# A change to a kernel

A Trainium2 kernel in Tile for eight cores. Each change is traced through the code before it is run; then its result is given, and at the end why.

## The inputs

From the reference program:

~~~python
D_MODEL = 1024
BATCH = 1
SEQ = 512
DEPTH = 1
NSA_HEADS = 16
NSA_KV_GROUPS = 4
NSA_Q_PER_GROUP = NSA_HEADS // NSA_KV_GROUPS
NSA_HEAD_DIM = 64
CMP_BLOCK = 32
CMP_STRIDE = 16
CMP_HIDDEN = 4 * NSA_HEAD_DIM
SEL_BLOCK = 64
SEL_TOPK = 8
WINDOW = 512
Q_BLOCK = 64
SSM_D_INNER = 2 * D_MODEL
SSM_HEAD_DIM = 64
SSM_HEADS = SSM_D_INNER // SSM_HEAD_DIM
SSM_GROUPS = 4
SSM_STATE = 128
SSM_CONV = 4
SSM_CHUNK = 128
FFN_HIDDEN = 2816
FFN_CONV = 3
Q_W = NSA_HEADS * NSA_HEAD_DIM
KV_W = NSA_KV_GROUPS * NSA_HEAD_DIM
NSA_GATE_W = 3 * NSA_HEADS
SSM_BC_W = SSM_GROUPS * SSM_STATE
SSM_XBC_W = SSM_D_INNER + 2 * SSM_BC_W
IN_SIZES = (Q_W, KV_W, KV_W, KV_W, KV_W, KV_W, KV_W, NSA_GATE_W, SSM_D_INNER, SSM_XBC_W, SSM_HEADS, D_MODEL, D_MODEL)
IN_W = Q_W + 6 * KV_W + NSA_GATE_W + SSM_D_INNER + SSM_XBC_W + SSM_HEADS + 2 * D_MODEL
EPS = 1e-6
NEG_INF = -1e30
kernel_name = 'hybrid_nsa_ssd_convglu_block'
~~~

The reference program's inputs, by name, type and shape, before any split over the cores:

~~~text
x: bfloat16 [1, 512, 1024]
norm1_w: bfloat16 [1, 1024]
w_in: bfloat16 [1, 1024, 9808]
nsa_q_gain: bfloat16 [1, 64]
nsa_k_gain: bfloat16 [1, 3, 64]
cmp_pe_k: bfloat16 [1, 32, 64]
cmp_pe_v: bfloat16 [1, 32, 64]
cmp_wk1: bfloat16 [1, 2048, 256]
cmp_wk2: bfloat16 [1, 256, 64]
cmp_wv1: bfloat16 [1, 2048, 256]
cmp_wv2: bfloat16 [1, 256, 64]
ssm_conv_w: bfloat16 [1, 4, 3072]
ssm_conv_b: bfloat16 [1, 3072]
ssm_dt_bias: bfloat16 [1, 32]
ssm_a_log: bfloat16 [1, 32]
ssm_d: bfloat16 [1, 32]
ssm_norm_w: bfloat16 [1, 2048]
w_proj_a: bfloat16 [1, 1024, 1024]
w_proj_b: bfloat16 [1, 2048, 1024]
w_out: bfloat16 [1, 1024, 1024]
norm2_w: bfloat16 [1, 1024]
ffn_w_up: bfloat16 [1, 1024, 5632]
ffn_conv_w: bfloat16 [1, 3, 5632]
ffn_conv_b: bfloat16 [1, 5632]
ffn_w_down: bfloat16 [1, 2816, 1024]
~~~

## The kernel

This version passes the check below. Parts that the changes do not touch are left out, as marked.

~~~python
import numpy as np
import ml_dtypes
import concourse.bass as bass
from concourse import mybir
from concourse.kernels.custom_comms.mesh import tile_mesh_allgather_device, tile_mesh_alltoall_device
BF = mybir.dt.bfloat16
F32 = mybir.dt.float32
AF = mybir.ActivationFunctionType
ALU = mybir.AluOpType
AX = mybir.AxisListType
NEG = -1e30
EPS = 1e-6
def input_shard_spec():
    return {}
def _consts():
    bf = ml_dtypes.bfloat16
    i = np.arange(128)
    ident = np.eye(128)
    m1 = np.where(i[None, :] > i[:, None], NEG, 0.0)
    tgt = (i[:, None] > i[None, :]).astype(float)
    tle = (i[:, None] <= i[None, :]).astype(float)
    ones = np.ones((128, 128))
    bd = (i[:, None] // 64 == i[None, :] // 64).astype(float)
# ... lines 24 to 50 left out
def kernel(tc, ins, outs):
# ... lines 52 to 54 left out
    sy = nc.sync
    V, A, PE, PL = nc.vector, nc.scalar, nc.tensor, nc.gpsimd
    SET_LN = "natural_log_exp_and_others"
# ... lines 58 to 63 left out
    w_in = ins["w_in"][0]
    gates = {}
    def gated(key, out, in_):
        d = sy.dma_start(out=out, in_=in_)
        gates.setdefault(key, []).append(d)
    def open_gate(key, inst):
        for d in gates[key]:
            tc.add_manual_dep(d.ins, inst.ins.name, mybir.DependencyInfo(mybir.DependencyClass.Sync, mybir.DependencyReason.DATA))
    g_kc, g_b, g_a = "kc", "b", "a"
    def a2a(dst, src):
        tile_mesh_alltoall_device(tc, dst, src, "R p S f -> S p R f", replica_groups=G8)
# ... lines 75 to 81 stand in the diff
        pe2 = e2.enter_context(tc.tile_pool(name="e2", bufs=1, side="right", reuse_waits="tile"))
        wk = e2.enter_context(tc.tile_pool(name="wk", bufs=2, side="right", reuse_waits="tile"))
        psA = st.enter_context(tc.tile_pool(name="psA", bufs=6, space=bass.MemoryType.PSUM))
        psB = st.enter_context(tc.tile_pool(name="psB", bufs=2, space=bass.MemoryType.PSUM))
        def T(shape, dt, name):
            return sb.tile(shape, dt, name=name)
        def T1(shape, dt, name):
            return pe1.tile(shape, dt, name=name)
        def T2(shape, dt, name):
            return pe2.tile(shape, dt, name=name)
        def bank(pool=psA, tag="bk"):
            return pool.tile([128, 512], F32, name="bk", tag=tag)
        xt = T1([128, 4, 1024], BF, "xt")
        xs_ap = ins["x"][0].rearrange("(t p) d -> p t d", p=128)
        cb = T([128, 7 * 128], BF, "cb")
        A.dma_start(out=cb[:, 0:128], in_=bigd[:, 0:128])
        for t in range(4):
            (sy if t % 2 else A).dma_start(out=xt[:, t, :], in_=xs_ap[:, t, :])
        ident, m1, tgt, tle, ones, bd, cm1 = [cb[:, 128 * i:128 * i + 128] for i in range(7)]
        PM = T([128, 128], BF, "PM")
        PL.memset(PM[:], 0.0)
        R = {"n1w": 0, "kg": 8, "qg": 9, "pe": 10}
        PC = T([5, 512], BF, "PC")
        sy.dma_start(out=PM[0:8, :], in_=ins["norm1_w"][0].rearrange("(k p) -> k p", p=128))
        psp = sy.partition_id()
        par = psp & 1
        grp2 = psp & 6
        def wload(name, segs, eng=sy):
            n = sum(s[1] for s in segs)
            w = T1([128, 8, n], BF, name)
            o = 0
            for off, c in segs:
                eng.dma_start(out=w[:, :, o:o + c],
                              in_=w_in[:, bass.ds(off, c)].rearrange("(k p) c -> p k c", p=128))
                o += c
# ... lines 117 to 138 stand in the diff
            sy.dma_start(out=dtb[:, 4 * i:4 * i + 4], in_=ins[nm][0:1, bass.ds(psp * 4, 4)].broadcast_to([128, 4]))
        sy.dma_start(out=PM[8:9, :], in_=ins["nsa_k_gain"][0:1, 1:3, :].rearrange("a b d -> a (b d)"))
        for h in range(2):
# ... lines 142 to 148 stand in the diff
        QT1 = T2([96, 2, 512], BF, "QT1")
        QT2 = T2([96, 2, 512], BF, "QT2")
        sy.dma_start(out=QT1[64:96, :, :], in_=slqd[bass.ds(psp, 1), :, :, :].rearrange("a r h q -> r (a h) q"))
        slab = T([128, 2, 32], BF, "slab")
        sy.dma_start(out=slab[:].rearrange("p a b -> p (a b)"), in_=slad[bass.ds(psp, 1), :].broadcast_to([128, 64]))
        cm2 = T([32, 512], BF, "cm2")
# ... lines 155 to 160 stand in the diff
        sy.dma_start(out=PM2[0:8, :], in_=ins["norm2_w"][0].rearrange("(k p) -> k p", p=128))
        sy.dma_start(out=PM2[8:10, :], in_=ins["ssm_norm_w"][0, bass.ds(psp * 256, 256)].rearrange("(i p) -> i p", p=128))
        FW = (128, 128, 96)
        for gv in range(2):
            for i in range(3):
                sy.dma_start(out=PM2[12 + 9 * gv + 3 * i:15 + 9 * gv + 3 * i, 0:FW[i]],
                             in_=ins["ffn_conv_w"][0, :, bass.ds(psp * 352 + 2816 * gv + 128 * i, FW[i])])
            sy.dma_start(out=PM2[30 + 3 * gv:32 + 3 * gv, :],
                         in_=ins["ffn_conv_b"][0, bass.ds(psp * 352 + 2816 * gv, 256)].rearrange("(i p) -> i p", p=128))
            sy.dma_start(out=PM2[32 + 3 * gv:33 + 3 * gv, 0:96],
# ... lines 171 to 177 stand in the diff
        epsb = T([128, 1], F32, "epsb")
        PL.memset(epsb[:], EPS)
        onf = T([128, 128], F32, "onf")
        PL.memset(onf[:], 1.0)
        idf = T([128, 128], F32, "idf")
        V.tensor_copy(idf[:], ident)
        PMT = T([128, 128], F32, "PMT")
        PCT = T([128, 4, 8], F32, "PCT")
        hT = T1([128, 8, 512], BF, "hT")
        def tp(dst, src, n, cols=128):
            b = bank()
            bb = b[:, 0:64].bitcast(BF)[0:cols, 0:n]
            PE.transpose(bb, src, ident[0:n, 0:n])
            V.tensor_copy(dst, bb)
        def pc(name, i=0, n=1):
            return PMT[:, R[name] + i:R[name] + i + n]
        tp(PMT[:, 0:8], PM[0:8, :], 8)
        xb = [bank() for _ in range(4)]
        xv = [b[:].bitcast(BF).rearrange("p (k q) -> p k q", k=2) for b in xb]
# ... lines 197 to 207 stand in the diff
        dg1 = T1([128, 4, 128], F32, "dg1")
        b = bank()
        for t in range(4):
            V.tensor_scalar(dg1[:, t, :], idf[:], rs[:, t:t + 1], None, ALU.mult)
            PE.matmul(b[:, 128 * t:128 * t + 128], onf[:], dg1[:, t, :], start=True, stop=True)
        rb = T1([128, 512], F32, "rb")
# ... lines 214 to 220 stand in the diff
                V.scalar_tensor_tensor(hT[:, k, :], xv[k // 2][:, k % 2, :], pc("n1w", k), rb[:], ALU.mult, ALU.mult)
        def proj(w, c0, n=128):
            b = bank()
            for k in range(8):
                PE.matmul(b[0:n, :], w[:, k, c0:c0 + n], hT[:, k, :], start=k == 0, stop=k == 7)
            return b
        dgs = T1([128, 16, 128], BF, "dgs")
        for i in range(4):
# ... lines 229 to 235 stand in the diff
        wsrc = [(wxs, 0), (wxs, 128), (wB, 0), (wC, 0)]
        def conv(i):
            b2 = bank()
# ... lines 239 to 294 stand in the diff
        for t in range(4):
            b = bank()
            for k in range(8):
# ... lines 298 to 308 stand in the diff
        adt = T([128, 4, 4], F32, "adt")
        ah = T([128, 2, 16], BF, "ah")
        ahf = T([128, 2, 16], F32, "ahf")
        aneg = T([128, 4], F32, "aneg")
        dtbf = T([128, 12], F32, "dtbf")
        V.tensor_copy(dtbf[:], dtb[:])
# ... lines 315 to 325 stand in the diff
        V.tensor_copy(ah[:, 0, :], adf)
# ... lines 327 to 401 stand in the diff
        def ssd_state(c):
            b = bank()
            PE.matmul(b[:, 0:256], Bt[:, c, :], xdd[:, c].rearrange("p h d -> p (h d)"), start=True, stop=True)
            if c == 0:
                V.tensor_copy(prev[:, 1, :], b[:, 0:256])
            else:
                pt = wk.tile([128, 256], F32, name="pt", tag="pt")
                PL.tensor_tensor(pt[:].rearrange("p (h d) -> p h d", h=4), prev[:, c, :].rearrange("p (h d) -> p h d", h=4),
                                 ed[:, 2, c, :].unsqueeze(2).broadcast_to([128, 4, 64]), ALU.mult)
                V.tensor_tensor(prev[:, c + 1, :], pt[:], b[:, 0:256], ALU.add)
            PL.tensor_copy(prb[:, c + 1, :], prev[:, c + 1, :])
        mts = []
        def ssd_a(c):
            cs = slice(128 * c, 128 * c + 128)
            sg = wk.tile([128, 2, 4, 128], BF, name="sg", tag="sg")
            PL.tensor_tensor(sg[:, 0], tle.unsqueeze(1).broadcast_to([128, 4, 128]),
                             ah[:, 0, 4 * c:4 * c + 4].unsqueeze(2).broadcast_to([128, 4, 128]), ALU.mult)
            for h in range(4):
                V.tensor_scalar(sg[:, 1, h, :], tle, ahf[:, 1, 4 * c + h:4 * c + h + 1], None, ALU.mult)
            b2 = bank()
            PE.matmul(b2[:, 0:128], xT[:, 2, cs], xT[:, 3, cs], start=True, stop=True)
            cbm = wk.tile([128, 128], BF, name="cbm", tag="cbm")
            V.tensor_tensor(cbm[:], b2[:, 0:128], tle, ALU.mult)
            b = bank()
            for q in (1, 0):
                PE.matmul(b[:], tgt, sg[:, q].rearrange("p h l -> p (h l)"), start=q == 1, stop=q == 0)
            dc = wk.tile([128, 4, 128], BF, name="dc", tag="dc")
            A.activation(dc[:].rearrange("p h l -> p (h l)"), b[:], AF.Exp)
            mt = wk.tile([128, 4, 128], BF, name="mt", tag="mt")
            V.tensor_tensor(mt[:], dc[:], cbm[:].unsqueeze(1).broadcast_to([128, 4, 128]), ALU.mult)
            mts.append(mt)
        def ssd_b(c):
            cs = slice(128 * c, 128 * c + 128)
            mt = mts[c]
            b3 = bank()
            for h in range(4):
                PE.matmul(b3[:, 64 * h:64 * h + 64], mt[:, h, :], xd[:, c, h, :], start=True, stop=True)
            yc = wk.tile([128, 256], BF, name="yc", tag="yc")
            if c:
                PE.matmul(b3[:, 256:512], xT[:, 3, cs], prb[:, c, :], start=True, stop=True)
                yo = wk.tile([128, 256], F32, name="yo", tag="yo")
                V.tensor_tensor(yo[:].rearrange("p (h d) -> p h d", h=4), b3[:, 256:512].rearrange("p (h d) -> p h d", h=4),
                                ed[:, 0, c, :].unsqueeze(2).broadcast_to([128, 4, 64]), ALU.mult)
                V.tensor_tensor(yc[:], yo[:], b3[:, 0:256], ALU.add)
            else:
                V.tensor_copy(yc[:], b3[:, 0:256])
            b4 = bank()
            bv = b4[:, 0:128].bitcast(BF).rearrange("p (i l) -> p i l", i=2)
            for i in range(2):
# ... lines 451 to 456 stand in the diff
        kss = T([32, 2], F32, "kss")
        kcn = T([32, 64], BF, "kcn")
        def att_kc():
            open_gate(g_kc, V.tensor_copy(kcv[:], kcr[:, bass.ds(pdv & 6, 2), :]))
            V.tensor_copy(Vc[:, 0:64], kcv[:, 1, :])
            V.scalar_tensor_tensor(kcn[:], kcv[:, 0, :], 1.0, kcv[:, 0, :], ALU.mult, ALU.mult, accum_out=kss[:, 0:1])
            V.tensor_scalar(kss[:, 1:2], kss[:, 0:1], 1.0 / 64, EPS, ALU.mult, ALU.add)
            PL.tensor_tensor(kss[:, 1:2], kss[:, 1:2], mh[0:32, 0:1], ALU.pow)
            V.scalar_tensor_tensor(kcn[:], kcv[:, 0, :], kss[:, 1:2], kcg[:], ALU.mult, ALU.mult)
            b = bank()
            PE.transpose(b[0:64, 0:16].bitcast(BF), kcn[:], ident[0:32, 0:32])
            V.tensor_copy(KT[2][0:64, :], b[0:64, 0:16].bitcast(BF))
        KO = (0, 512, 896, 1152)
        AUG = T2([128, 4, 2, 32], BF, "AUG")
        PL.tensor_copy(AUG[:], slab[:].unsqueeze(1).broadcast_to([128, 4, 2, 32]))
        PT = T2([128, 4, 1280], BF, "PT")
        PTc = T2([32, 2, 512], BF, "PTc")
# ... lines 474 to 482 left out
        def att_p1(h, br):
            for t in range(4):
                b = bank()
                PE.matmul(b[:, 0:128 * t + 128], QT1[0:67, h, 128 * t:128 * t + 128], KT[br][0:67, 0:128 * t + 128], start=True, stop=False)
                PE.matmul(b[:, 128 * t:128 * t + 128], ident, m1, start=False, stop=True)
                V.tensor_reduce(AUG[:, t, h, 3 + br:4 + br], b[:, 0:128 * t + 128], AX.X, ALU.max, negate=True)
        def att_aug(h):
            b = bank()
            bv = b[64:96, 0:256].bitcast(BF)
            for t in range(4):
                PE.transpose(bv[:, 128 * t:128 * t + 128], AUG[:, t, h, :], ident)
            V.tensor_copy(QT2[64:96, h, :], bv)
        def att_p2(h, br):
            for kt in range(4):
                w = 512 - 128 * kt
                b = bank()
                PE.matmul(b[:, 0:w], KT[br][0:70, 128 * kt:128 * kt + 128], QT2[0:70, h, 128 * kt:512], start=True, stop=False)
                PE.matmul(b[:, 0:128], m1, ident, start=False, stop=True)
                A.activation(PT[:, 2 * h + br, KO[kt]:KO[kt] + w], b[:, 0:w], AF.Exp)
        def att_p2c(h):
            b = bank()
            PE.matmul(b[0:32, :], KT[2][0:70, :], QT2[0:70, h, :], start=True, stop=False)
            PE.matmul(b[0:32, :], ident[0:32, 0:32], cm2[:], start=False, stop=True)
            A.activation(PTc[:, h, :], b[0:32, :], AF.Exp)
        sna = T2([128, 8, 64], BF, "sna")
# ... lines 508 to 514 stand in the diff
                for br in range(2):
                    o = b[:, 65 * (3 * h + 1 + br):65 * (3 * h + 1 + br) + 65]
                    for kt in range(t + 1):
                        PE.matmul(o, PT[:, 2 * h + br, KO[kt] + 128 * (t - kt):KO[kt] + 128 * (t - kt) + 128], Vt[:, kt, br, :], start=kt == 0, stop=kt == t)
            ov = b[:, 0:390].rearrange("p (i d) -> p i d", i=6)
            rc = wk.tile([128, 6], F32, name="rc", tag="rc")
            V.reciprocal(rc[:], ov[:, :, 64])
            V.tensor_tensor(rc[:], rc[:], gsg[:, t, :], ALU.mult)
            if t == 0:
                V.tensor_scalar(rc[:, 0:6:3], rc[:, 0:6:3], vis0[:], None, ALU.mult)
            tm = wk.tile([128, 6, 64], F32, name="tm", tag="tm")
            V.tensor_tensor(tm[:], ov[:, :, 0:64], rc[:].unsqueeze(2).broadcast_to([128, 6, 64]), ALU.mult)
            tv = tm[:].rearrange("p (h r) d -> p h r d", h=2)
            ya = wk.tile([128, 2, 64], BF, name="ya", tag="ya")
            y2 = wk.tile([128, 2, 64], F32, name="y2", tag="y2")
            PL.tensor_tensor(y2[:], tv[:, :, 0, :], tv[:, :, 1, :], ALU.add)
            PL.tensor_tensor(ya[:], y2[:], tv[:, :, 2, :], ALU.add)
            b = bank()
# ... lines 533 to 556 stand in the diff
        snb = T2([128, 8, 3, 64], BF, "snb")
        b = bank(psB, "ov")
        for i in range(2):
            PL.tensor_tensor(yz[:, i, :], ysb[:, i, :], zs[:, i, :], ALU.mult) if i else V.tensor_tensor(yz[:, i, :], ysb[:, i, :], zs[:, i, :], ALU.mult)
            A.activation(yq[:, i, :], yz[:, i, :], AF.Square)
            PE.matmul(b[:], ones, yq[:, i, :], start=i == 0, stop=i == 1)
            V.tensor_scalar(snb[:, :, 1 + i - 1, :], yz[:, i, :].rearrange("p (s f) -> p s f", s=8), pc2("snw", i), None, ALU.mult)
        A.copy(snb[:, :, 2, :], b[:].rearrange("p (s f) -> p s f", s=8))
        rcb = T([128, 8, 3, 64], BF, "rcb")
        a2a(rcb[:].rearrange("p r a f -> p r (a f)"), snb[:].rearrange("p r a f -> p r (a f)"))
        att_p1(1, 1)
        att_aug(1)
        att_p2(1, 0)
# ... lines 570 to 575 stand in the diff
        rcg = T([128, 1], BF, "rcg")
        a2a(rca[:], sna[:])
        e2.close()
        pf = st.enter_context(tc.tile_pool(name="pf", bufs=1, side="right", reuse_waits="tile"))
        def TF(shape, dt, name):
            return pf.tile(shape, dt, name=name)
        gt = TF([128, 16, 64], F32, "gt")
        gtf = gt[:].rearrange("p a f -> p (a f)")
# ... lines 584 to 591 stand in the diff
        for k in range(8):
            PE.transpose(bv[:, k, :], xo[:, 128 * k:128 * k + 128], ident[0:64, 0:64])
        V.tensor_copy(xTo[:], bv)
# ... lines 595 to 614 stand in the diff
        V.tensor_tensor(mb[:], bb_[:], gt[:, 8:16, :].rearrange("p a f -> p (a f)"), ALU.mult)
        ba = bank()
        for j in range(8):
            for k in range(8):
                PE.matmul(ba[:, 64 * j:64 * j + 64], wpa[:, k, 128 * j:128 * j + 128], rca[:, k, :], start=k == 0, stop=k == 7)
        open_gate(g_a, PL.tensor_copy(rcg[:], rca[:, 0, 0:1]))
        V.tensor_tensor(ma[:], ba[:], gt[:, 0:8, :].rearrange("p a f -> p (a f)"), ALU.mult)
        V.tensor_tensor(mg[:].rearrange("p a f -> p (a f)"), ma[:], mb[:], ALU.add)
        b = bank()
        for j in range(8):
            for k in range(8):
                PE.matmul(b[:, 64 * j:64 * j + 64], wo[:, k, 128 * j:128 * j + 128], mg[:, k, :], start=k == 0, stop=k == 7)
        x2 = TF([128, 8, 64], F32, "x2")
        x2f = x2[:].rearrange("p a f -> p (a f)")
        V.tensor_tensor(x2f, b[:], xTo[:].rearrange("p a f -> p (a f)"), ALU.add)
        x2q = TF([128, 8, 64], BF, "x2q")
        A.activation(x2q[:].rearrange("p a f -> p (a f)"), x2f, AF.Square)
        x2w = TF([128, 8, 64], F32, "x2w")
        V.tensor_tensor(x2w[:], x2[:], pc2("n2w", 0, 8).unsqueeze(2).broadcast_to([128, 8, 64]), ALU.mult)
        b = bank()
        for k in range(8):
            PE.matmul(b[:, 0:64], ones, x2q[:, k, :], start=k == 0, stop=k == 7)
# ... lines 637 to 643 stand in the diff
            V.tensor_tensor(h2[c][:], x2w[:, 4 * c:4 * c + 4, :], r2[:].unsqueeze(1).broadcast_to([128, 4, 64]), ALU.mult)
            ag(h2a[c][:].rearrange("p r k f -> p r (k f)"), h2[c][:].rearrange("p k f -> p (k f)"))
        x2b = TF([128, 2, 8, 64], BF, "x2b")
        V.tensor_copy(x2b[:, 0], x2[:])
        V.tensor_tensor(x2b[:, 1], x2[:], x2b[:, 0], ALU.subtract)
        fpre = TF([128, 6, 514], BF, "fpre")
        PL.memset(fpre[:, :, 0:2], 0.0)
        act = TF([128, 3, 512], BF, "act")
        ub = [bank() for _ in range(6)]
        for c in range(2):
            for n in range(6):
                i, gv = n // 2, n % 2
                w = FW[i]
                for k in range(4):
                    PE.matmul(ub[n][0:w, :].rearrange("p (r f) -> p r f", r=8), wu[:, 4 * c + k, gv, 128 * i:128 * i + w],
                              h2a[c][:, :, k, :], start=c == 0 and k == 0, stop=c == 1 and k == 3)
                if c == 1:
                    (A.copy if gv == 0 else V.tensor_copy)(fpre[0:w, n, 2:514], ub[n][0:w, :])
        for i in range(3):
            w = FW[i]
            cps = []
            for gv in range(2):
                b2 = bank(psB, "ov")
# ... lines 667 to 684 left out
        for c in range(2):
# ... lines 686 to 696 left out
            ov = outs[0][0].rearrange("(r p) c -> p r c", p=64)
# ... lines 698 to 700 left out
~~~

## The check

Each version is built for the chip and then run in the instruction-level simulator with its race detector on. The run must end, and the outputs must be finite and agree with the reference within bounds. A version can fail by a data race, a semaphore race, a deadlock, NaN or inf, wrong values, a read of memory that it has not written, or a refusal by the build. The simulator fills memory that was never written with NaN and refuses most reads of bytes that still belong to an earlier tile. Tile gives a tile its slot at its first write; tiles of one tag take their slots in the order in which the code first writes them, while other ready work may be reordered; a deadlock over slots is found when the kernel is built. The race detector takes semaphore waits and drains, with what follows from them, as order. Queue order serves between TensorE's matmuls and transposes, except in the row-tile case below; on another engine it does not order a compute instruction's write after an earlier compute instruction's read, whatever the distance. It also counts as data races, when nothing orders them, two engines on one PSUM bank and 32-partition quadrant, reads included; two matmuls from different row tiles of one tiling mode into one bank and quadrant; and two Pool instructions in which different Q7 cores both read or both write the same 16 partitions, the cores being counted from each operand's start partition. A wait on an engine's compute instruction covers its earlier compute instructions. Most reads of SBUF or PSUM bytes last written under another tensor's name are refused, padding included.

## Change 1, to the kernel above

~~~diff
--- before.py
+++ after.py
@@ -75,7 +75,9 @@
     def ag(dst, src):
         tile_mesh_allgather_device(tc, dst, src, "R p f -> S p R f", replica_groups=G8)
     with ExitStack() as st:
-        st.enter_context(tc.manual_schedule(engines={mybir.EngineType.Activation}))
+        kp = tc.keep_in_program_order
+        def pre_table(name):
+            kp(A.preload_act_table_set(name))
         sb = st.enter_context(tc.tile_pool(name="sb", bufs=1, side="left"))
         e1, e2 = ExitStack(), ExitStack()
         pe1 = e1.enter_context(tc.tile_pool(name="e1", bufs=1, side="left", reuse_waits="tile"))
@@ -117,22 +119,14 @@
             return w
         wxs = wload("wxs", [(psp * 256 + 4656, 256)])
         A.dma_start(out=cb[:, 128:896], in_=bigd[:, 128:896])
-        wkc = wload("wkc", [(par * 256 + grp2 * 32 + 1024, 64)])
         cwv, cbv = ins["ssm_conv_w"][0], ins["ssm_conv_b"]
         for src, r, n in ((cwv, 0, 4), (cbv, 4, 1)):
             sy.dma_start(out=PC[r:r + n, 0:256], in_=src[:, bass.ds(psp * 256, 256)])
             sy.dma_start(out=PC[r:r + n, 256:512].rearrange("r (a c) -> r a c", a=2),
                          in_=src[:, 2048:3072].rearrange("r (a c) -> r a c", a=2)[:, :, bass.ds(grp2 * 64, 128)])
-        w1 = T1([128, 16, 256], BF, "w1")
-        w2 = T1([128, 2, 64], BF, "w2")
-        for cnd, a, b in ((par == 0, "cmp_wk1", "cmp_wk2"), (par == 1, "cmp_wv1", "cmp_wv2")):
-            sy.dma_start(out=w1[:], in_=ins[a][0].rearrange("(j p) c -> p j c", p=128), cond=cnd)
-            sy.dma_start(out=w2[:], in_=ins[b][0].rearrange("(j p) c -> p j c", p=128), cond=cnd)
-        sy.dma_start(out=PM[10:26, :], in_=ins["cmp_pe_k"][0].rearrange("(j u) d -> j (u d)", u=2), cond=par == 0)
-        sy.dma_start(out=PM[10:26, :], in_=ins["cmp_pe_v"][0].rearrange("(j u) d -> j (u d)", u=2), cond=par == 1)
         wB = wload("wB", [(grp2 * 64 + 6704, 128)])
         wC = wload("wC", [(grp2 * 64 + 7216, 128)])
-        wg = wload("wg", [(psp * 256 + 7760, 256)])
+        wz = wload("wz", [(psp * 256 + 2608, 256)])
         wv = wload("wv", [(grp2 * 32 + 1792, 64), (grp2 * 32 + 2304, 64), (psp * 6 + 2560, 6), (psp * 4 + 7728, 4)])
         dtb = T([128, 12], BF, "dtb")
         for i, nm in enumerate(("ssm_dt_bias", "ssm_a_log", "ssm_d")):
@@ -142,7 +136,14 @@
             sy.dma_start(out=PM[9:10, 64 * h:64 * h + 64], in_=ins["nsa_q_gain"][0:1, :])
         wkk = wload("wkk", [(grp2 * 32 + 1536, 64), (grp2 * 32 + 2048, 64)])
         wq = wload("wq", [(psp * 128, 128)])
-        wz = wload("wz", [(psp * 256 + 2608, 256)])
+        wkc = wload("wkc", [(par * 256 + grp2 * 32 + 1024, 64)])
+        w1 = T1([128, 16, 256], BF, "w1")
+        w2 = T1([128, 2, 64], BF, "w2")
+        for cnd, a, b in ((par == 0, "cmp_wk1", "cmp_wk2"), (par == 1, "cmp_wv1", "cmp_wv2")):
+            sy.dma_start(out=w1[:], in_=ins[a][0].rearrange("(j p) c -> p j c", p=128), cond=cnd)
+            sy.dma_start(out=w2[:], in_=ins[b][0].rearrange("(j p) c -> p j c", p=128), cond=cnd)
+        sy.dma_start(out=PM[10:26, :], in_=ins["cmp_pe_k"][0].rearrange("(j u) d -> j (u d)", u=2), cond=par == 0)
+        sy.dma_start(out=PM[10:26, :], in_=ins["cmp_pe_v"][0].rearrange("(j u) d -> j (u d)", u=2), cond=par == 1)
         KT = [T2([96, 512], BF, "KTs"), T2([96, 512], BF, "KTw"), T2([96, 32], BF, "KTc")]
         for i, (o, n) in enumerate(((0, 512), (512, 512), (1024, 32))):
             sy.dma_start(out=KT[i][64:96, :], in_=kaugd[:, o:o + n])
@@ -155,6 +156,9 @@
         sy.dma_start(out=cm2[:], in_=cm2d[:, :])
         kcg = T([32, 64], BF, "kcg")
         sy.dma_start(out=kcg[:], in_=ins["nsa_k_gain"][0:1, 0, :].broadcast_to([32, 64]))
+        wg = wload("wg", [(psp * 256 + 7760, 256)])
+        xo = T([64, 1024], BF, "xo")
+        sy.dma_start(out=xo[:], in_=ins["x"][0, bass.ds(psp * 64, 64), :])
         PM2 = T([128, 128], BF, "PM2")
         PL.memset(PM2[:], 0.0)
         R2 = {"n2w": 0, "snw": 8, "fw": 12, "fb": 30}
@@ -171,7 +175,7 @@
                          in_=ins["ffn_conv_b"][0:1, bass.ds(psp * 352 + 2816 * gv + 256, 96)])
         ppl = PL.partition_id()
         pdv = V.partition_id()
-        A.preload_act_table_set("silu_and_others")
+        pre_table("silu_and_others")
         ss = T([128, 4], F32, "ss")
         mh = T([128, 4], F32, "mh")
         PL.memset(mh[:], -0.5)
@@ -197,11 +201,11 @@
         for t in range(4):
             for k in range(8):
                 PE.transpose(xv[k // 2][:, k % 2, 128 * t:128 * t + 128], xt[:, t, 128 * k:128 * k + 128], ident)
-            jk = wk.tile([128, 1024], BF, name="jk", tag="jk")
+            jk = wk.tile([128, 512], F32, name="jk", tag="jk")
             if t % 2 == 0:
-                A.activation(jk[:], xt[:, t, :], AF.Square, accum_out=ss[:, t:t + 1])
+                A.activation(jk[:].bitcast(BF), xt[:, t, :], AF.Square, accum_out=ss[:, t:t + 1])
             else:
-                V.scalar_tensor_tensor(jk[:], xt[:, t, :], 1.0, xt[:, t, :], ALU.mult, ALU.mult, accum_out=ss[:, t:t + 1])
+                V.scalar_tensor_tensor(jk[:].bitcast(BF), xt[:, t, :], 1.0, xt[:, t, :], ALU.mult, ALU.mult, accum_out=ss[:, t:t + 1])
         rs = T([128, 4], F32, "rs")
         V.tensor_scalar(rs[:], ss[:], 1.0 / 1024, EPS, ALU.mult, ALU.add)
         PL.tensor_tensor(rs[:], rs[:], mh[:], ALU.pow)
@@ -214,7 +218,7 @@
         A.copy(rb[:], b[:])
         for k in range(8):
             if k % 3 == 2:
-                xw = wk.tile([128, 512], F32, name="xw", tag="xw")
+                xw = wk.tile([128, 512], F32, name="jk", tag="jk")
                 A.activation(xw[:], xv[k // 2][:, k % 2, :], AF.Copy, scale=pc("n1w", k))
                 PL.tensor_tensor(hT[:, k, :], xw[:], rb[:], ALU.mult)
             else:
@@ -229,7 +233,10 @@
             tp(PCT[:, i, 0:5], PC[:, 128 * i:128 * i + 128], 5)
         for i in range(4):
             for j in range(4):
-                V.tensor_scalar(dgs[:, 4 * i + j, :], ident, PCT[:, i, j:j + 1], None, ALU.mult)
+                if i == 1:
+                    A.activation(dgs[:, 4 * i + j, :], ident, AF.Copy, scale=PCT[:, i, j:j + 1])
+                else:
+                    (PL if i > 1 else V).tensor_scalar(dgs[:, 4 * i + j, :], ident, PCT[:, i, j:j + 1], None, ALU.mult)
         xT = T2([128, 4, 512], BF, "xT")
         pre = T1([128, 4, 515], BF, "pre")
         PL.memset(pre[:, :, 0:3], 0.0)
@@ -239,56 +246,18 @@
             for j in range(4):
                 PE.matmul(b2[:], dgs[:, 4 * i + j, :], pre[:, i, j:j + 512], start=j == 0, stop=j == 3)
             A.activation(xT[:, i, :], b2[:], AF.Silu, bias=PCT[:, i, 4:5])
-        X2 = T1([128, 16, 32], BF, "X2")
-        kcr = T([32, 8, 64], BF, "kcr")
-        def compress_in():
-            b = bank()
-            for u in range(2):
-                for k in range(8):
-                    PE.matmul(b[64 * u:64 * u + 64, 0:256], wkc[:, k, :], hT[:, k, u::2], start=k == 0, stop=k == 7)
-            bv = b[:, 0:256].rearrange("p (c j) -> p j c", j=8)
-            V.tensor_copy(X2[:, 0:8, 0:31], bv[:, :, 0:31])
-            V.tensor_copy(X2[:, 8:16, 0:31], bv[:, :, 1:32])
-        def compress_mlp():
-            b = bank()
-            bb = b[:, 0:64].bitcast(BF)
-            PE.transpose(bb, PM[:], ident)
-            V.tensor_copy(PMT[:, 8:26], bb[:, 8:26])
-            V.tensor_copy(X2[:, :, 31], pc("pe", 0, 16))
-            b = bank()
-            for hb in range(2):
-                for j in range(16):
-                    PE.matmul(b[:, 32 * hb:32 * hb + 32], w1[:, j, 128 * hb:128 * hb + 128], X2[:, j, :], start=j == 0, stop=j == 15)
-            hid = T([128, 2, 32], F32, "hid")
-            hie = T([128, 2, 32], F32, "hie")
-            hib = T([128, 2, 32], BF, "hib")
-            bv = b[:, 0:64].rearrange("p (a c) -> p a c", a=2)
-            hpe = T([128, 2], F32, "hpe")
-            V.tensor_copy(hpe[:], bv[:, :, 31])
-            V.tensor_tensor(hid[:], bv, hpe[:].unsqueeze(2).broadcast_to([128, 2, 32]), ALU.add)
-            A.activation(hib[:], hid[:], AF.Silu)
-            b = bank()
-            for hb in range(2):
-                PE.matmul(b[0:32, 0:64], hib[:, hb, :], w2[:, hb, :], start=hb == 0, stop=hb == 1)
-            kcs = T([32, 64], BF, "kcs")
-            V.tensor_copy(kcs[:], b[0:32, 0:64])
-            ag(kcr[:], kcs[:])
         for i in range(4):
             b = proj(*wsrc[i])
             (V.tensor_copy if i % 2 else A.copy)(pre[:, i, 3:515], b[:])
             if i:
                 conv(i - 1)
-            if i == 1:
-                compress_in()
-            if i == 3:
+        zs = T2([128, 2, 512], BF, "zs")
+        for i in range(2):
+            b = proj(wz, 128 * i)
+            A.activation(zs[:, i, :], b[:], AF.Silu)
+            if i == 0:
                 conv(3)
-                compress_mlp()
-        gs = T2([128, 8, 2, 64], BF, "gs")
-        for i in range(2):
-            b = proj(wg, 128 * i)
-            A.copy(gs[:, :, i, :], b[:].rearrange("p (s f) -> p s f", s=8))
-        gr = T([128, 8, 2, 64], BF, "gr")
-        a2a(gr[:].rearrange("p r a f -> p r (a f)"), gs[:].rearrange("p r a f -> p r (a f)"))
+        pre_table(SET_LN)
         Vt = T2([128, 4, 2, 65], BF, "Vt")
         PL.memset(Vt[:, :, :, 64:65], 1.0)
         gdt = T([128, 4, 10], F32, "gdt")
@@ -298,11 +267,6 @@
                 PE.matmul(b[:, 0:138], hT[:, k, 128 * t:128 * t + 128], wv[:, k, :], start=k == 0, stop=k == 7)
             V.tensor_copy(gdt[:, t, :], b[:, 128:138])
             A.copy(Vt[:, t, :, 0:64], b[:, 0:128].rearrange("p (a d) -> p a d", a=2))
-        zs = T2([128, 2, 512], BF, "zs")
-        for i in range(2):
-            b = proj(wz, 128 * i)
-            A.activation(zs[:, i, :], b[:], AF.Silu)
-        A.preload_act_table_set(SET_LN)
         dtx = T([128, 4, 4], F32, "dtx")
         dta = T([128, 4, 4], F32, "dta")
         dt = T([128, 4, 4], F32, "dt")
@@ -315,11 +279,11 @@
         sd = T([128, 2], F32, "sd")
         for hh in range(2):
             PL.tensor_copy(sd[64 * hh:64 * hh + 64, :], dtbf[64 * hh:64 * hh + 64, 8 + hh:12:2])
-        A.activation(aneg[:], dtbf[:, 4:8], AF.Exp)
+        kp(A.activation(aneg[:], dtbf[:, 4:8], AF.Exp))
         V.tensor_tensor(dtx[:], gdt[:, :, 6:10], dtbf[:, 0:4].unsqueeze(1).broadcast_to([128, 4, 4]), ALU.add)
-        A.activation(dta[:], dtx[:], AF.Abs)
+        kp(A.activation(dta[:], dtx[:], AF.Abs))
         A.activation(dta[:], dta[:], AF.Exp, scale=-1.0)
-        A.activation(dta[:], dta[:], AF.Ln, bias=1.0)
+        kp(A.activation(dta[:], dta[:], AF.Ln, bias=1.0))
         V.scalar_tensor_tensor(dt[:], dtx[:], 0.0, dta[:], ALU.max, ALU.add)
         V.scalar_tensor_tensor(adt[:], dt[:], -1.0, aneg[:].unsqueeze(1).broadcast_to([128, 4, 4]), ALU.mult, ALU.mult)
         adf = adt[:].rearrange("p a b -> p (a b)")
@@ -327,75 +291,9 @@
         V.tensor_tensor(ah[:, 1, :], adf, ah[:, 0, :], ALU.subtract)
         V.tensor_copy(ahf[:], ah[:])
         gsg = T([128, 4, 6], F32, "gsg")
-        A.activation(gsg[:], gdt[:, :, 0:6], AF.Exp, scale=-1.0)
+        kp(A.activation(gsg[:], gdt[:, :, 0:6], AF.Exp, scale=-1.0))
         V.tensor_scalar(gsg[:], gsg[:], 1.0, None, ALU.add)
         V.reciprocal(gsg[:], gsg[:])
-        qgs = T([128, 1], F32, "qgs")
-        V.tensor_scalar(qgs[:], pc("qg"), 0.125, None, ALU.mult)
-        qk = [proj(wkk, 0), proj(wq, 0)]
-        for b, gain, dsts in ((qk[0], pc("kg"), (KT[0][0:64, :], KT[1][0:64, :])),
-                              (qk[1], qgs[:], (QT1[0:64, 0, :], QT1[0:64, 1, :]))):
-            sq = wk.tile([128, 512], BF, name="sq", tag="sq")
-            A.activation(sq[:], b[:], AF.Square)
-            b2 = bank(psB, "ov")
-            PE.matmul(b2[:], bd, sq[:], start=True, stop=True)
-            ms = wk.tile([128, 512], F32, name="ms", tag="ms")
-            A.activation(ms[:], b2[:], AF.Ln, scale=1.0 / 64, bias=epsb[:])
-            A.activation(ms[:], ms[:], AF.Exp, scale=-0.5)
-            for h in range(2):
-                s = slice(64 * h, 64 * h + 64)
-                V.scalar_tensor_tensor(dsts[h], b[s, :], gain[s, :], ms[s, :], ALU.mult, ALU.mult)
-        for h in range(2):
-            PL.tensor_copy(QT2[0:64, h, :], QT1[0:64, h, :])
-        wpb = T([128, 16, 1024], BF, "wpb")
-        for c in range(8):
-            gated(g_kc, out=wpb[:, 2 * c:2 * c + 2, :],
-                         in_=ins["w_proj_b"][0, 256 * c:256 * c + 256, :].rearrange("(k p) c -> p k c", p=128))
-        wpa = T([128, 8, 1024], BF, "wpa")
-        for c in range(4):
-            gated(g_kc, out=wpa[:, 2 * c:2 * c + 2, :],
-                         in_=ins["w_proj_a"][0, 256 * c:256 * c + 256, :].rearrange("(k p) c -> p k c", p=128))
-        e1.close()
-        pl1 = st.enter_context(tc.tile_pool(name="l1", bufs=1, side="left", reuse_waits="tile"))
-        wo = pl1.tile([128, 8, 1024], BF, name="wo")
-        for c in range(4):
-            gated(g_b, out=wo[:, 2 * c:2 * c + 2, :],
-                         in_=ins["w_out"][0, 256 * c:256 * c + 256, :].rearrange("(k p) c -> p k c", p=128))
-        wu = pl1.tile([128, 8, 2, 352], BF, name="wu")
-        for c in range(2):
-            for gv in range(2):
-                gated(g_a, out=wu[:, 4 * c:4 * c + 4, gv, :],
-                             in_=ins["ffn_w_up"][0, 512 * c:512 * c + 512, bass.ds(psp * 352 + 2816 * gv, 352)].rearrange("(k p) c -> p k c", p=128))
-        wd = pl1.tile([128, 3, 1024], BF, name="wd")
-        for i in range(3):
-            gated(g_a, out=wd[0:FW[i], i, :], in_=ins["ffn_w_down"][0, bass.ds(psp * 352 + 128 * i, FW[i]), :])
-        PMT2 = T([128, 128], F32, "PMT2")
-        b = bank()
-        bb = b[:, 0:64].bitcast(BF)
-        PE.transpose(bb, PM2[:], ident)
-        V.tensor_copy(PMT2[:], bb)
-        def pc2(name, i=0, n=1):
-            return PMT2[:, R2[name] + i:R2[name] + i + n]
-        b = bank()
-        for i, m in enumerate((tle, tgt, ones)):
-            for q in range(2):
-                PE.matmul(b[:, 16 * i:16 * i + 16], m, ah[:, q, :], start=q == 0, stop=q == 1)
-        ed = T2([128, 3, 4, 4], F32, "ed")
-        A.activation(ed[:].rearrange("p a b c -> p (a b c)"), b[:, 0:48], AF.Exp)
-        xd = T2([128, 4, 4, 64], BF, "xd")
-        xdd = T2([128, 4, 4, 64], BF, "xdd")
-        Bt = T2([128, 3, 128], BF, "Bt")
-        for c in range(4):
-            cs = slice(128 * c, 128 * c + 128)
-            b = bank()
-            bv = b[:, 0:192].bitcast(BF)
-            for i in range(3 if c < 3 else 2):
-                PE.transpose(bv[:, 128 * i:128 * i + 128], xT[:, i, cs], ident)
-            V.tensor_tensor(xd[:, c], bv[:, 0:256].rearrange("p (h d) -> p h d", h=4),
-                            dt[:, c, :].unsqueeze(2).broadcast_to([128, 4, 64]), ALU.mult)
-            if c < 3:
-                A.copy(Bt[:, c, :], bv[:, 256:384])
-                PL.tensor_tensor(xdd[:, c], xd[:, c], ed[:, 1, c, :].unsqueeze(2).broadcast_to([128, 4, 64]), ALU.mult)
         prev = T2([128, 4, 256], F32, "prev")
         prb = T2([128, 4, 256], BF, "prb")
         ysb = T2([128, 2, 512], F32, "ysb")
@@ -451,6 +349,23 @@
                 PE.transpose(bv[:, i, :], yc[:, 128 * i:128 * i + 128], ident)
             for i in range(2):
                 V.scalar_tensor_tensor(ysb[:, i, cs], xT[:, i, cs], sd[:, i:i + 1], bv[:, i, :], ALU.mult, ALU.add)
+        qgs = T([128, 1], F32, "qgs")
+        V.tensor_scalar(qgs[:], pc("qg"), 0.125, None, ALU.mult)
+        qk = [proj(wkk, 0), proj(wq, 0)]
+        for b, gain, dsts in ((qk[0], pc("kg"), (KT[0][0:64, :], KT[1][0:64, :])),
+                              (qk[1], qgs[:], (QT1[0:64, 0, :], QT1[0:64, 1, :]))):
+            sq = wk.tile([128, 512], BF, name="sq", tag="sq")
+            A.activation(sq[:], b[:], AF.Square)
+            b2 = bank(psB, "ov")
+            PE.matmul(b2[:], bd, sq[:], start=True, stop=True)
+            ms = wk.tile([128, 512], F32, name="ms", tag="ms")
+            kp(A.activation(ms[:], b2[:], AF.Ln, scale=1.0 / 64, bias=epsb[:]))
+            A.activation(ms[:], ms[:], AF.Exp, scale=-0.5)
+            for h in range(2):
+                s = slice(64 * h, 64 * h + 64)
+                V.scalar_tensor_tensor(dsts[h], b[s, :], gain[s, :], ms[s, :], ALU.mult, ALU.mult)
+        for h in range(2):
+            PL.tensor_copy(QT2[0:64, h, :], QT1[0:64, h, :])
         kcv = T([32, 2, 64], BF, "kcv")
         Vc = T([32, 65], BF, "Vc")
         PL.memset(Vc[:, 64:65], 1.0)
@@ -508,7 +423,7 @@
         vis0 = T([128, 1], F32, "vis0")
         V.tensor_scalar(vis0[:], cm1[:, 0:1], -1e29, None, ALU.is_gt)
         def att_pv(t):
-            b = bank(psB, "ov")
+            b = bank()
             for h in range(2):
                 o = b[:, 65 * (3 * h):65 * (3 * h) + 65]
                 PE.matmul(o, PTc[:, h, 128 * t:128 * t + 128], Vc[:], start=True, stop=True)
@@ -533,24 +448,118 @@
             bv = b[:, 0:64].bitcast(BF)
             PE.transpose(bv, ya[:].rearrange("p a b -> p (a b)"), ident)
             V.tensor_copy(sna[:, 2 * t:2 * t + 2, :], bv.rearrange("p (s f) -> p s f", s=2))
-        att_kc()
+        PMT2 = T([128, 128], F32, "PMT2")
+        b = bank()
+        bb = b[:, 0:64].bitcast(BF)
+        PE.transpose(bb, PM2[:], ident)
+        V.tensor_copy(PMT2[:], bb)
+        def pc2(name, i=0, n=1):
+            return PMT2[:, R2[name] + i:R2[name] + i + n]
+        b = bank()
+        for i, m in enumerate((tle, tgt, ones)):
+            for q in range(2):
+                PE.matmul(b[:, 16 * i:16 * i + 16], m, ah[:, q, :], start=q == 0, stop=q == 1)
+        ed = T2([128, 3, 4, 4], F32, "ed")
+        A.activation(ed[:].rearrange("p a b c -> p (a b c)"), b[:, 0:48], AF.Exp)
+        xd = T2([128, 4, 4, 64], BF, "xd")
+        xdd = T2([128, 4, 4, 64], BF, "xdd")
+        Bt = T2([128, 3, 128], BF, "Bt")
+        for c in range(4):
+            cs = slice(128 * c, 128 * c + 128)
+            b = bank()
+            bv = b[:, 0:192].bitcast(BF)
+            for i in range(3 if c < 3 else 2):
+                PE.transpose(bv[:, 128 * i:128 * i + 128], xT[:, i, cs], ident)
+            V.tensor_tensor(xd[:, c], bv[:, 0:256].rearrange("p (h d) -> p h d", h=4),
+                            dt[:, c, :].unsqueeze(2).broadcast_to([128, 4, 64]), ALU.mult)
+            if c < 3:
+                A.copy(Bt[:, c, :], bv[:, 256:384])
+                PL.tensor_tensor(xdd[:, c], xd[:, c], ed[:, 1, c, :].unsqueeze(2).broadcast_to([128, 4, 64]), ALU.mult)
+        X2 = T1([128, 16, 32], BF, "X2")
+        kcr = T([32, 8, 64], BF, "kcr")
+        def compress_in():
+            b = bank()
+            for u in range(2):
+                for k in range(8):
+                    PE.matmul(b[64 * u:64 * u + 64, 0:256], wkc[:, k, :], hT[:, k, u::2], start=k == 0, stop=k == 7)
+            bv = b[:, 0:256].rearrange("p (c j) -> p j c", j=8)
+            V.tensor_copy(X2[:, 0:8, 0:31], bv[:, :, 0:31])
+            V.tensor_copy(X2[:, 8:16, 0:31], bv[:, :, 1:32])
+        def compress_mlp():
+            b = bank()
+            bb = b[:, 0:64].bitcast(BF)
+            PE.transpose(bb, PM[:], ident)
+            V.tensor_copy(PMT[:, 8:26], bb[:, 8:26])
+            V.tensor_copy(X2[:, :, 31], pc("pe", 0, 16))
+            b = bank()
+            for hb in range(2):
+                for j in range(16):
+                    PE.matmul(b[:, 32 * hb:32 * hb + 32], w1[:, j, 128 * hb:128 * hb + 128], X2[:, j, :], start=j == 0, stop=j == 15)
+            hid = T([128, 2, 32], F32, "hid")
+            hie = T([128, 2, 32], F32, "hie")
+            hib = T([128, 2, 32], BF, "hib")
+            bv = b[:, 0:64].rearrange("p (a c) -> p a c", a=2)
+            hpe = T([128, 2], F32, "hpe")
+            V.tensor_copy(hpe[:], bv[:, :, 31])
+            V.tensor_tensor(hid[:], bv, hpe[:].unsqueeze(2).broadcast_to([128, 2, 32]), ALU.add)
+            A.activation(hie[:], hid[:], AF.Exp, scale=-1.0)
+            A.activation(hie[:], hie[:], AF.Ln, bias=1.0)
+            A.activation(hie[:], hie[:], AF.Exp, scale=-1.0)
+            V.tensor_tensor(hib[:], hid[:], hie[:], ALU.mult)
+            b = bank()
+            for hb in range(2):
+                PE.matmul(b[0:32, 0:64], hib[:, hb, :], w2[:, hb, :], start=hb == 0, stop=hb == 1)
+            kcs = T([32, 64], BF, "kcs")
+            V.tensor_copy(kcs[:], b[0:32, 0:64])
+            ag(kcr[:], kcs[:])
         ssd_state(0)
         ssd_a(0)
         ssd_state(1)
+        ssd_state(2)
+        compress_in()
+        compress_mlp()
+        att_p1(0, 0)
         ssd_a(1)
-        att_p1(0, 0)
-        ssd_state(2)
         ssd_b(0)
         att_p1(0, 1)
+        gs = T2([128, 8, 2, 64], BF, "gs")
+        for i in range(2):
+            b = proj(wg, 128 * i)
+            A.copy(gs[:, :, i, :], b[:].rearrange("p (s f) -> p s f", s=8))
+        gr = T([128, 8, 2, 64], BF, "gr")
+        a2a(gr[:].rearrange("p r a f -> p r (a f)"), gs[:].rearrange("p r a f -> p r (a f)"))
+        wpb = T([128, 16, 1024], BF, "wpb")
+        for c in range(8):
+            gated(g_kc, out=wpb[:, 2 * c:2 * c + 2, :],
+                         in_=ins["w_proj_b"][0, 256 * c:256 * c + 256, :].rearrange("(k p) c -> p k c", p=128))
+        wpa = T([128, 8, 1024], BF, "wpa")
+        for c in range(4):
+            gated(g_kc, out=wpa[:, 2 * c:2 * c + 2, :],
+                         in_=ins["w_proj_a"][0, 256 * c:256 * c + 256, :].rearrange("(k p) c -> p k c", p=128))
+        e1.close()
+        pl1 = st.enter_context(tc.tile_pool(name="l1", bufs=1, side="left", reuse_waits="tile"))
+        wo = pl1.tile([128, 8, 1024], BF, name="wo")
+        for c in range(4):
+            gated(g_b, out=wo[:, 2 * c:2 * c + 2, :],
+                         in_=ins["w_out"][0, 256 * c:256 * c + 256, :].rearrange("(k p) c -> p k c", p=128))
+        wu = pl1.tile([128, 8, 2, 352], BF, name="wu")
+        for c in range(2):
+            for gv in range(2):
+                gated(g_a, out=wu[:, 4 * c:4 * c + 4, gv, :],
+                             in_=ins["ffn_w_up"][0, 512 * c:512 * c + 512, bass.ds(psp * 352 + 2816 * gv, 352)].rearrange("(k p) c -> p k c", p=128))
+        wd = pl1.tile([128, 3, 1024], BF, name="wd")
+        for i in range(3):
+            gated(g_a, out=wd[0:FW[i], i, :], in_=ins["ffn_w_down"][0, bass.ds(psp * 352 + 128 * i, FW[i]), :])
+        ssd_a(2)
         ssd_b(1)
-        ssd_a(2)
+        att_kc()
         att_p1c()
         att_aug(0)
+        att_p2(0, 0)
         ssd_a(3)
-        att_p2(0, 0)
         ssd_b(2)
+        att_p2(0, 1)
         att_p1(1, 0)
-        att_p2(0, 1)
         ssd_b(3)
         yz = ysb
         yq = T2([128, 2, 512], BF, "yq")
@@ -570,6 +579,20 @@
         att_p2(1, 1)
         att_p2c(0)
         att_p2c(1)
+        sq4 = T([128, 4, 64], F32, "sq4")
+        rv = rcb[:, :, 2, :].rearrange("p (g u) f -> p g u f", u=2)
+        open_gate(g_b, V.tensor_tensor(sq4[:], rv[:, :, 0, :], rv[:, :, 1, :], ALU.add))
+        A.activation(sq4[:], sq4[:], AF.Ln, scale=1.0 / 512, bias=epsb[:])
+        A.activation(sq4[:], sq4[:], AF.Exp, scale=-0.5)
+        yn = T([128, 8, 2, 64], BF, "yn")
+        for u in range(2):
+            V.tensor_tensor(yn[:].rearrange("p (g u) i f -> p g u i f", u=2)[:, :, u],
+                            rcb[:].rearrange("p (g u) i f -> p g u i f", u=2)[:, :, u, 0:2, :],
+                            sq4[:].unsqueeze(2).broadcast_to([128, 4, 2, 64]), ALU.mult)
+        bb_ = bank(psB, "ov")
+        for j in range(8):
+            for k in range(16):
+                PE.matmul(bb_[:, 64 * j:64 * j + 64], wpb[:, k, 128 * j:128 * j + 128], yn[:, k // 2, k % 2, :], start=k == 0, stop=k == 15)
         for t in range(4):
             att_pv(t)
         rca = T([128, 8, 64], BF, "rca")
@@ -584,8 +607,6 @@
         A.activation(gtf, gr[:].rearrange("p r a f -> p (r a f)"), AF.Exp, scale=-1.0)
         A.activation(gtf, gtf, AF.Ln, bias=1.0)
         A.activation(gtf, gtf, AF.Exp, scale=-1.0)
-        xo = TF([64, 1024], BF, "xo")
-        gated(g_b, xo[:], ins["x"][0, bass.ds(psp * 64, 64), :])
         xTo = TF([128, 8, 64], F32, "xTo")
         b = bank()
         bv = b[:, 0:256].bitcast(BF).rearrange("p (k q) -> p k q", k=8)
@@ -595,20 +616,6 @@
         fdg = TF([128, 18, 128], BF, "fdg")
         for i in range(18):
             V.tensor_scalar(fdg[:, i, :], ident, pc2("fw", i), None, ALU.mult)
-        sq4 = TF([128, 4, 64], F32, "sq4")
-        rv = rcb[:, :, 2, :].rearrange("p (g u) f -> p g u f", u=2)
-        open_gate(g_b, V.tensor_tensor(sq4[:], rv[:, :, 0, :], rv[:, :, 1, :], ALU.add))
-        A.activation(sq4[:], sq4[:], AF.Ln, scale=1.0 / 512, bias=epsb[:])
-        A.activation(sq4[:], sq4[:], AF.Exp, scale=-0.5)
-        yn = TF([128, 8, 2, 64], BF, "yn")
-        for u in range(2):
-            V.tensor_tensor(yn[:].rearrange("p (g u) i f -> p g u i f", u=2)[:, :, u],
-                            rcb[:].rearrange("p (g u) i f -> p g u i f", u=2)[:, :, u, 0:2, :],
-                            sq4[:].unsqueeze(2).broadcast_to([128, 4, 2, 64]), ALU.mult)
-        bb_ = bank()
-        for j in range(8):
-            for k in range(16):
-                PE.matmul(bb_[:, 64 * j:64 * j + 64], wpb[:, k, 128 * j:128 * j + 128], yn[:, k // 2, k % 2, :], start=k == 0, stop=k == 15)
         ma = TF([128, 512], F32, "ma")
         mb = TF([128, 512], F32, "mb")
         mg = TF([128, 8, 64], BF, "mg")
@@ -637,7 +644,7 @@
         r2 = TF([128, 64], F32, "r2")
         A.activation(r2[:], b[:, 0:64], AF.Ln, scale=1.0 / 1024, bias=epsb[:])
         A.activation(r2[:], r2[:], AF.Exp, scale=-0.5)
-        A.preload_act_table_set("silu_and_others")
+        pre_table("silu_and_others")
         h2 = [TF([128, 4, 64], BF, f"h2{c}") for c in range(2)]
         h2a = [TF([128, 8, 4, 64], BF, f"h2a{c}") for c in range(2)]
         for c in range(2):
~~~

### Trace

1. Hunks in order.
 - `manual_schedule` on Activation goes; `kp` and `pre_table` come.
 - Loads reorder: `wkc`, `w1`, `w2` and `PM[10:26]` move later, `wz` earlier, `wg` after `kcg`; `xo` moves to pool sb, ungated.
 - `jk` becomes [128,512] F32 read as BF; `xw` joins tag "jk".
 - `dgs`: i=1 on ScalarE, i=2,3 on Pool.
 - `compress_in`, `compress_mlp` and the `gs`/`gr` block leave the front; `zs` and `SET_LN` come earlier.
 - The `qk` block moves behind the `ssd_b` definition; `PMT2`, `ed`, `xd`, `xdd`, `Bt` and the compress functions come after `att_pv`.
 - `att_pv` takes its bank from psA.
 - Calls reorder: `compress_mlp()` after `ssd_state(2)`; weights and `e1.close()` before `ssd_a(2)`.
 - `sq4`, `yn` move to sb, before `att_pv`; `bb_` takes psB.

2. Load order. `wz` is written by its DMA before `proj(wz, ...)`; `wkc`, `w1`, `w2` are written before `compress_in()` and `compress_mlp()` are called. `PM[10:26]` is still loaded after `PL.memset(PM[:], 0.0)`, and Tile orders that overlap. `par` selects one of two conditional DMAs, so each core gets one. These close.

3. Tag "jk". Four `jk` tiles, then `xw` at k=2 and k=5, make six tiles over two slots, all 2048 bytes. `bitcast(BF)` gives 1024 columns, matching `xt[:, t, :]`. The first `xw` replaces the third `jk`, which nothing reads, so the slot frees. Shapes agree.

4. `dgs` on Pool: `ident` and `PCT` are SBUF operands starting at partition 0, as does the output, so each Q7 core stays on its own 16 partitions. The Trainium skill's PSUM page bars GpSimd from PSUM; no operand lies there. ScalarE may take a [128,1] pointer scale. Legal.

5. Activation tables. `xT` and `zs` use Silu, then `pre_table(SET_LN)`; later Abs, Exp, Ln, Square and Copy follow. Can a reordered Silu meet the wrong table? The Trainium skill's activation page says a pass of the compiler back end puts a load before every activation that needs one. How `keep_in_program_order` treats calls without it is not printed. No fault is shown here.

6. `compress_mlp` computes `hie` = exp(-ln(1+exp(-hid))), the sigmoid, and `hid`*`hie` is silu. `hie` is written by the first Exp before it is read. Same function as before.

7. Does everything that ran after `compress_mlp()` still do so? Its lines also include
 `V.tensor_copy(PMT[:, 8:26], bb[:, 8:26])`.
 That fills PMT columns 8 to 25. The only other printed write to PMT is `tp(PMT[:, 0:8], PM[0:8, :], 8)`, columns 0 to 7. With `R = {"n1w": 0, "kg": 8, "qg": 9, "pe": 10}`, `pc("kg")` is PMT[:, 8:9] and `pc("qg")` is PMT[:, 9:10].

8. The readers of those columns: `V.tensor_scalar(qgs[:], pc("qg"), 0.125, None, ALU.mult)` and, in the two-trip loop, `gain[s, :]` with `pc("kg")` on trip 0 and `qgs` on trip 1. These are straight code at the level of the kernel, run after `def ssd_b` is defined. In the old version the loop `for i in range(4)` called `compress_mlp()` at i=3, ahead of them. That call is removed, and the loop now calls only `conv(i - 1)`.

9. Where is the new call? After the definitions of `att_pv`, `compress_in` and `compress_mlp`: `ssd_state(0)`, `ssd_a(0)`, `ssd_state(1)`, `ssd_state(2)`, `compress_in()`, `compress_mlp()`. It is traced after the `qk` block. Could the scheduler lift the PMT write above the read? Tile derives dependencies from traced order: read first, write second is a write-after-read, so the copy is held behind the read. On every schedule `qgs` reads column 9 before any write. `tp` never covers it, and no memset of PMT is printed. The lines left out, 474 to 482 and beyond, come after the block or ahead of the allocation of PMT. Thus bytes 36 to 39 of each PMT row are unwritten at the read. Trip 0 reads column 8, bytes 32 to 35, in the same state. This is followed to a failure.

10. Remaining places. `ed`, `xd`, `xdd`, `Bt` are written before the first `ssd_state(0)`, and `pc2` is defined before its use. The `mt` tag has two slots: a(0), a(1), b(0), a(2), b(1), a(3), b(2), b(3). Tile 2 takes slot 0 after `ssd_b(0)` read it; tile 3 takes slot 1 after `ssd_b(1)`. No cycle.

11. psB has two slots: the `snb` bank, then `bb_`, held until the `mb` multiply; the FFN `b2` follows. `att_pv` on psA holds at most two of six banks each trip. `ub` takes six of psA later, when `bb_` is not among them. No slot cycle.

12. Gates. `gated(g_kc, ...)` runs before `att_kc()`, `g_b` entries (`wo`) before `sq4`, `g_a` before `rcg`, so the dictionary keys exist. `sq4` waits on `rcb`, whose all-to-all needs `snb`. `wo` reuses e1 space after `compress_mlp` and `proj(wg)` end, neither of which needs `wo`. No cycle.

13. sb about 70384 bytes, e1 61880, e2 49680, wk 2×14360 = 28720; sum 210664, plus roughly 400 bytes of padding, under about 208 KiB. The net change is +5120 for `xo`, `sq4`, `yn` minus 4096 for the merged tag. Tiles in left-out lines cannot be added, so a small doubt remains, but the printed ones fit.

14. Weighing: the space doubt is only possible, while the PMT read is certain on every schedule and stands ahead of all attention. The simulator holds NaN in those never-written bytes, and the first bad event would be the read itself, at `qgs`, before NaN could spread through `QT1` to the output. The forecast is a failure by a read of unwritten memory.

Verdict before the run: it reads memory that it has not written, or goes out of bounds (chance of passing: 3 in 100).

### Result

The version read memory that it had not written, or went out of bounds.

~~~text
concourse.bass_interp.WorkerFailure: Worker process crashed during simulation: 1 (exit code 1), 2 (exit code 1), 3 (exit code 1), 4 (exit code 1), 5 (exit code 1), 8 (exit code 1)
Worker 1 raised RuntimeError: Attempt to read data for sbuf tensor PMT_212 (id: 37) accessed memory that's uninitialized
(The other workers' errors are in this exception's `raised`, and on stderr.)
~~~

## Trying a fix

Steps 7 to 9 found this: the message's `PMT_212` is `PMT`, whose columns 8 and 9 `qgs` and `gain` read ahead of `compress_mlp()`. The repair fills both before `qgs`; rows 0 to 9 of `PM` suffice, so the late `cmp_pe` loads need not be awaited.

~~~diff
--- before.py
+++ after.py
@@ -351,4 +351,8 @@
                 V.scalar_tensor_tensor(ysb[:, i, cs], xT[:, i, cs], sd[:, i:i + 1], bv[:, i, :], ALU.mult, ALU.add)
         qgs = T([128, 1], F32, "qgs")
+        b = bank()
+        bb = b[:, 0:64].bitcast(BF)[:, 0:10]
+        PE.transpose(bb, PM[0:10, :], ident[0:10, 0:10])
+        V.tensor_copy(PMT[:, 8:10], bb[:, 8:10])
         V.tensor_scalar(qgs[:], pc("qg"), 0.125, None, ALU.mult)
         qk = [proj(wkk, 0), proj(wq, 0)]
@@ -490,5 +494,5 @@
             bb = b[:, 0:64].bitcast(BF)
             PE.transpose(bb, PM[:], ident)
-            V.tensor_copy(PMT[:, 8:26], bb[:, 8:26])
+            V.tensor_copy(PMT[:, 10:26], bb[:, 10:26])
             V.tensor_copy(X2[:, :, 31], pc("pe", 0, 16))
             b = bank()
~~~

The gain rows are loaded before the new transpose, which starts at partition 0, and its copy fills `PMT` columns 8 and 9 before both readers. `compress_mlp()` then fills only 10 to 25. One short-lived psA bank is added and no SBUF. The remaining risk is a fault that the early stop hid, such as in the reordered gates, slots or activation tables; none was found on the printed lines. Chance of passing: 82 in 100.

The patched version passed the check.

The run confirms that, with both hunks, the gains are in `PMT` before their first readers and that no hidden fault stops the check; the patched version was not run on a chip. This is a cure and undoes no part of the change. It costs one more transpose and one more copy. The second hunk only spares columns 8 and 9 a rewrite with the same values; the first hunk was not run without it. No other printed place needs mending.

## Why change 1 failed

The rule, that bytes must be written before they are read, comes from the check. Before the change, these lines were protected by the place of the helper's call in the projection loop, at i == 3, ahead of both gain readers. By the code a chip would be harmed too (not run): k and q would be scaled by whatever those columns held.

The trace in hindsight. Steps 7 to 9 decided it and hold: the side effect hidden in the helper, the two gain columns, and the write-after-read order that makes the failure certain on every schedule.

Recounted, the sum in step 13 holds: 70384 + 61880 + 49680 + 28720 = 210664, below about 208 KiB. Its doubt about space is settled, since the failing version was built and simulated, and the patched version has the same SBUF tiles.

Step 5 rested on how the builder treats activations outside `keep_in_program_order`, which is not printed. The patched version keeps those lines, so the check does not object to them. The `mt` order of step 10, the psB order of step 11 and the gates of step 12 also stand unchanged in the patched version, which only draws one more psA bank. Step 11's list is incomplete: the two `b2` banks of the `qk` loop take psB before the `snb` bank. Each is free once its `AF.Ln` has read it, so the conclusion holds.

To carry over. When a call to a helper function is moved later, list every buffer the helper fills, and check each reader outside it that is traced between the old and the new place. A shared parameter tile filled as a side effect is easily left unwritten there.
